# A change to a kernel

A Trainium2 kernel in Tile. Each change is traced through the code before it is run; then its result is given, and at the end why.

## The inputs

From the reference program:

~~~python
D_MODEL = 1024
BATCH = 1
SEQ = 256
DEPTH = 2
D_MIX = D_MODEL
GLA_HEADS = 4
GLA_DK = 64
GLA_DV = 128
GLA_QK = GLA_HEADS * GLA_DK
GLA_WIDTH = GLA_HEADS * GLA_DV
GLA_LOWRANK = 16
GLA_TAU = 16.0
GLA_CHUNK = 64
SSD_HEADS = 8
SSD_HEADDIM = 64
SSD_WIDTH = SSD_HEADS * SSD_HEADDIM
SSD_GROUPS = 2
SSD_STATE = 64
SSD_BC = SSD_GROUPS * SSD_STATE
SSD_CONV = 4
SSD_CONV_DIM = SSD_WIDTH + 2 * SSD_BC
SSD_CHUNK = 128
D_FF = 3584
N_EXPERTS = 8
TOP_K = 2
EPS = 1e-6
IN_SIZES = (GLA_QK, GLA_QK, GLA_WIDTH, GLA_WIDTH, GLA_LOWRANK,
            SSD_WIDTH, SSD_WIDTH, SSD_BC, SSD_BC, SSD_HEADS)
IN_SPLITS = [int(s) for s in np.cumsum(IN_SIZES)[:-1]]
D_IN_PROJ = int(sum(IN_SIZES))
kernel_name = "hybrid_gla_ssd_adaln_moe_trunk"
~~~

The reference program's inputs, by name, type and shape:

~~~text
x: float32 [1, 256, 1024]
c: float32 [1, 1024]
ada_w: float32 [2, 1024, 6144]
ada_b: float32 [2, 6144]
norm1_w: float32 [2, 1024]
w_in: float32 [2, 1024, 2840]
gla_a_w: float32 [2, 16, 256]
gla_a_b: float32 [2, 256]
gla_norm_w: float32 [2, 128]
conv_w: float32 [2, 4, 768]
conv_b: float32 [2, 768]
dt_bias: float32 [2, 8]
a_log: float32 [2, 8]
d_skip: float32 [2, 8]
ssd_norm_w: float32 [2, 512]
w_out: float32 [2, 1024, 1024]
norm2_w: float32 [2, 1024]
ffn_w_gate: float32 [1, 1024, 3584]
ffn_w_up: float32 [1, 1024, 3584]
ffn_w_down: float32 [1, 3584, 1024]
router_w: float32 [1, 1024, 8]
moe_w_gate: float32 [1, 8, 1024, 3584]
moe_w_up: float32 [1, 8, 1024, 3584]
moe_w_down: float32 [1, 8, 3584, 1024]
final_norm_w: float32 [1024]
~~~

## The kernel

This version passes the check below. Parts that the changes do not touch are left out, as marked.

~~~python
from collections import deque
from contextlib import ExitStack
import concourse.bass as bass
import concourse.tile as tile
from concourse import mybir
from concourse._compat import with_exitstack
F = mybir.dt.float32
R = mybir.dt.float32r
BF = mybir.dt.bfloat16
I32 = mybir.dt.int32
U32 = mybir.dt.uint32
AF = mybir.ActivationFunctionType
OP = mybir.AluOpType
AX = mybir.AxisListType
P = 128
D = 1024
DK = D // P
NL = 2
# ... lines 19 to 21 left out
NE = 8
EPS = 1e-6
# ... lines 24 to 28 left out
def trunk(ctx: ExitStack, tc: tile.TileContext, a: dict, out: bass.AP):
    nc = tc.nc
    pe, dve, act, pool, sp = nc.tensor, nc.vector, nc.scalar, nc.gpsimd, nc.sync
    const = ctx.enter_context(tc.tile_pool(name="const", bufs=1))
    wpool = ctx.enter_context(tc.tile_pool(name="wpool", bufs=NH))
    main = ctx.enter_context(tc.tile_pool(name="main", bufs=1))
    psum = ctx.enter_context(tc.tile_pool(name="psum", bufs=1, space=bass.MemoryType.PSUM))
    ctx.enter_context(tc.manual_schedule())
    uid = [0]
    def nm(s):
        uid[0] += 1
        return f"{s}_{uid[0]}"
    def ps_mm():
        return psum.tile([P, 512], F, name=nm("mm"), tag="mm", bufs=3)
    def ps_t():
        return psum.tile([P, 512], F, name=nm("pt"), tag="t", bufs=1)
    def ps_y():
        return psum.tile([P, 2, 512], F, name=nm("y"), tag="y", bufs=2)
    def halves_of(t):
        return slice(t * P, (t + 1) * P)
    plan = []
    state = {"dma": 0, "next": 0, "part": None, "out": 0, "hold": False}
    raws, ready, later = {}, deque(), deque()
    def w_item(view, shape):
        plan.append(("w", view, shape))
    def ada_item(l, j, i):
        plan.append(("ada", (l, j, i), [2, D]))
    def pump():
        n = sum(1 for i in raws if i >= state["next"])
        while n < RAW and state["dma"] < len(plan):
            i = state["dma"]
            kind, what, shape = plan[i]
# ... lines 61 to 63 left out
            if kind == "ada":
                l, j, k = what
                view = a["ada_w"][l, k * 256:(k + 1) * 256, j * D:(j + 1) * D].rearrange("(k p) n -> p k n", p=P)
            elif kind == "adah":
                l, j, hf, k = what
                c0 = j * D + hf * 512
                view = a["ada_w"][l, k * 512:(k + 1) * 512, c0:c0 + 512].rearrange("(k p) n -> p k n", p=P)
# ... lines 71 to 76 stand in the diff
    def split_half(r, shape, i):
        n = shape[0] // 2
        src = r[:, i * n:(i + 1) * n]
        h = wpool.tile([P, n] + shape[1:], R, name=nm("wh"), tag="wh", bufs=NH)
        act.activation(h, src, AF.Copy)
        lo = wpool.tile([P, n] + shape[1:], R, name=nm("wl"), tag="wl", bufs=NH)
        dve.tensor_tensor(lo, src, h.bitcast(F), op=OP.subtract)
        return i * n, n, h, lo
    def fill(limit=99):
        while limit and state["out"] < NH and state["next"] < len(plan):
            i = state["next"]
            kind, what, shape = plan[i]
            if kind == "bar":
                return
            r = raws[i]
            if kind == "w":
                if state["part"] is None:
                    ready.append(split_half(r, shape, 0))
                    state["part"] = 1
                    state["out"] += 1
                    limit -= 1
                    continue
                ready.append(split_half(r, shape, 1))
                state["part"] = None
                state["out"] += 1
                limit -= 1
            elif kind == "ada":
                ada_sum(*what, r)
            else:
                ada_half_sum(*what, r)
            state["next"] += 1
            del raws[i]
            pump()
    def pass_bar():
        assert plan[state["next"]][0] == "bar"
        state["next"] += 1
        pump()
        fill()
    def w_next():
        return ready.popleft()
    def w_done(n=1):
# ... lines 118 to 120 left out
        if not state["hold"]:
            fill()
    first = main.tile([P, 512], F, name="first", tag="rt", bufs=2)
    prow, brow, c_rows, jp = first[:102, 0:P], first[:96, P:256], first[:DK, 256:384], first[:, 384:512].bitcast(I32)
    sp.dma_start(c_rows, a["c"].rearrange("b (k p) -> (b k) p", p=P))
    x = main.tile([P, 2, D], F, name="x")
    for t in range(2):
        act.dma_start(x[:, t, :], a["x"][0, t * P:(t + 1) * P, :])
    pool.iota(jp, pattern=[[1, P]], base=0, channel_multiplier=-1)
    ident = const.tile([P, P], F, name="ident")
    dve.tensor_scalar(ident, jp, 0.0, None, op0=OP.is_equal)
    mhalf = const.tile([P, 8], F, name="mhalf")
    pool.memset(mhalf, -0.5)
# ... lines 134 to 140 stand in the diff
        sp.dma_start(brow, a["ada_b"].rearrange("l (s p) -> (l s) p", p=P))
        r0 = 0
        for name, n in (("norm1_w", 16), ("norm2_w", 16), ("gla_norm_w", 2), ("ssd_norm_w", 8), ("conv_b", 12)):
            sp.dma_start(prow[r0:r0 + n, :], a[name].rearrange("l (k p) -> (l k) p", p=P))
            r0 += n
        sp.dma_start(prow[r0:r0 + 48, :], a["conv_w"].rearrange("l w (k p) -> (l w k) p", p=P))
    for l in range(NL):
        pool.dma_start(sw[:, l, :, 0:16], a["w_in"][l, :, 1536:1552].rearrange("(k p) n -> p k n", p=P))
        pool.dma_start(sw[:, l, :, 16:24], a["w_in"][l, :, 2832:2840].rearrange("(k p) n -> p k n", p=P))
# ... lines 150 to 156 stand in the diff
    pcol = const.tile([P, 102], F, name="pcol")
    bcol = const.tile([P, 2, 6, DK], F, name="bcol")
    mods = const.tile([P, NL, 6, DK], F, name="mods")
    msum = const.tile([P, NL, 6, DK], F, name="msum")
    pt = ps_t()
    pe.transpose(pt[:, :DK], c_rows, ident[:DK, :DK])
    act.activation(s_col, pt[:, :DK], AF.Silu)
    tri = const.tile([P, P], F, name="tri")
    dve.tensor_scalar(tri, jp, 0.0, None, op0=OP.is_ge)
    strib = const.tile([P, P], BF, name="strib")
    dve.tensor_scalar(strib, jp, 0.0, None, op0=OP.is_gt)
    btri = const.tile([P, P], F, name="btri")
# ... lines 169 to 171 left out
    onesb = const.tile([P, P], BF, name="onesb")
    pool.memset(onesb, 1.0)
    iota_s = const.tile([P, P], F, name="iota_s")
# ... lines 175 to 178 left out
    def make_cols():
        p = ps_t()
        pe.transpose(p[:, :102], prow, ident[:102, :102])
        pe.transpose(p[:, 128:224], brow, ident[:96, :96])
        dve.tensor_copy(pcol, p[:, :102])
        dve.tensor_copy(bcol.rearrange("p l j k -> p (l j k)"), p[:, 128:224])
    wide = {}
    def mult_add(acc, w, k):
        if k == 0:
            dve.tensor_scalar(acc, w, s_col[:, k:k + 1], None, op0=OP.mult)
        else:
            dve.scalar_tensor_tensor(acc, w, s_col[:, k:k + 1], acc, op0=OP.mult, op1=OP.add)
    def ada_cols(l, j, hf):
        ks = slice(4 * hf, 4 * hf + 4)
        p = ps_t()
        for k in range(4):
            pe.transpose(p[:, k * P:(k + 1) * P], wide[l, j][:, hf, k * P:(k + 1) * P], ident)
        junk = main.tile([P, 512], F, name=nm("rt"), tag="rt", bufs=2)
        for k in range(4):
            act.activation(junk[:, k * P:(k + 1) * P], p[:, k * P:(k + 1) * P], AF.Copy,
# ... lines 199 to 208 stand in the diff
                later.popleft()()
            wide[l, j] = main.tile([P, 2, 512], F, name=nm("acc"), tag="adaacc", bufs=1)
        acc = wide[l, j].rearrange("p h n -> p (h n)")
        for kk in range(2):
            mult_add(acc, r[:, kk], 2 * i + kk)
        if i == 3:
            later.append(lambda: None)
            later.append(lambda: ada_cols(l, j, 0))
            later.append(lambda: ada_cols(l, j, 1))
    def mm3(ps, xh, xl, wh, wl, start, stop):
        pe.matmul(ps, xh, wh, start=start, stop=False)
        pe.matmul(ps, xl, wh, start=False, stop=False)
        pe.matmul(ps, xh, wl, start=False, stop=stop)
    def row_bcast(col):
        row = main.tile([P, D], F, name=nm("row"), tag="row", bufs=1)
        for hf in range(2):
            p = ps_mm()
            for k in range(4):
                kk = hf * 4 + k
                pe.matmul(p[:, k * P:(k + 1) * P], col[:, kk:kk + 1].to_broadcast([P, P]), ident,
                          start=True, stop=True)
            act.activation(row[:, hf * 512:(hf + 1) * 512], p, AF.Copy)
        return row
    def rstd(ss, n, width):
        r = main.tile([P, n], F, name=nm("rs"), tag="rs", bufs=4)
# ... lines 234 to 261 stand in the diff
                dve.tensor_scalar(tmp[:, k], src[:, k], scale[k], None, op0=OP.mult)
            else:
                act.activation(dst_h[:, k], src[:, k], AF.Identity, scale=scale[k], bias=shift[k])
                dve.tensor_scalar(tmp[:, k], src[:, k], scale[k], shift[k], op0=OP.mult, op1=OP.add)
        dve.tensor_tensor(dst_l, tmp, dst_h.bitcast(F), op=OP.subtract)
    def new_hT():
        h = main.tile([P, DK, 256], R, name=nm("hTh"), tag="hTh")
        lo = main.tile([P, DK, 256], R, name=nm("hTl"), tag="hTl")
        return h, lo
    def norm_cols(l, base, jsc, hf):
        am = main.tile([P, 4], F, name=nm("amh"), tag="amh", bufs=2)
        b0 = base + l * 8 + 4 * hf
# ... lines 274 to 293 stand in the diff
    def last_parts(k0s):
        parts = []
        for k0 in k0s:
            for _ in range(2):
# ... lines 298 to 338 stand in the diff
    cst = const.tile([P, NE], F, name="cst")
    def router_consts():
        dve.scalar_tensor_tensor(am, mods[:, 1, 4], 1.0, pcol[:, 24:32], op0=OP.add, op1=OP.mult)
        dve.tensor_tensor(rwa, rw, am[:, :, None].to_broadcast([P, DK, NE]), op=OP.mult)
        p = ps_t()
        for k in range(DK):
            pe.matmul(p[:, :NE], mods[:, 1, 3, k:k + 1].to_broadcast([P, P]), rw[:, k], start=k == 0, stop=k == 7)
        dve.tensor_copy(cst, p[:, :NE])
    def wview(l, c0, c1, k0, k1):
        return a["w_in"][l, k0 * P:k1 * P, c0:c1].rearrange("(k p) n -> p k n", p=P)
    def tok_part(ps, hT, t, part, base=0):
        k0, n, wh, wl = part
        for k in range(n):
            kk = base + k0 + k
            mm3(ps, hT[0][:, kk, halves_of(t)], hT[1][:, kk, halves_of(t)], wh[:, k], wl[:, k], kk == 0, kk == 7)
    def col_part(pss, hT, part, base=0):
        k0, n, wh, wl = part
        for ct, ps in enumerate(pss):
            cs = slice(ct * P, (ct + 1) * P)
            for k in range(n):
                kk = base + k0 + k
                mm3(ps, wh[:, k, cs], wl[:, k, cs], hT[0][:, kk], hT[1][:, kk], kk == 0, kk == 7)
    def first_t0(pss, held):
        def go(hT):
            pss.extend([ps_mm(), ps_mm()])
            for _ in range(2):
                part = w_next()
                held.append(part)
                tok_part(pss[0], hT, 0, part, 0)
        return go
    def first_rest(pss, held, hT):
        for part in held:
            tok_part(pss[1], hT, 1, part, 0)
            w_done()
        for _ in range(2):
            part = w_next()
            for t in range(2):
                tok_part(pss[t], hT, t, part, 4)
            w_done()
    def mixer(l, mp, hT, pz, held):
        swh = mp.tile([P, DK, 24], R, name=nm("swh"), tag="swh")
        swl = mp.tile([P, DK, 24], R, name=nm("swl"), tag="swl")
        def small_split():
            act.activation(swh, sw[:, l], AF.Copy)
            dve.tensor_tensor(swl, sw[:, l], swh.bitcast(F), op=OP.subtract)
        def q_parts(n, base):
            for _ in range(n):
# ... lines 386 to 404 stand in the diff
                    for t in range(2):
# ... lines 406 to 411 stand in the diff
            small_split()
        else:
            small_split()
# ... lines 415 to 434 stand in the diff
        pool.memset(qep, 0.0)
        xin = mp.tile([P, 6, 259], F, name=nm("xin"), tag="xm", bufs=1)
        pool.memset(xin[:, :, 0:3], 0.0)
        att = []
        for t in range(2):
            z_t = mp.tile([P, 4, P], F, name=nm("attm"), tag=f"attm{t}")
            pool.memset(z_t, 0.0)
            att.append(z_t)
# ... lines 443 to 445 left out
        for c in range(3):
            z_t = mp.tile([P, 4, P], F, name=nm("spad"), tag=f"spad{c}")
            pool.memset(z_t, 0.0)
            s_pad.append(z_t)
        s_ssd = mp.tile([P, 512], F, name=nm("sssd"), tag="sssd")
        pool.memset(s_ssd, 0.0)
# ... lines 452 to 459 stand in the diff
            pe.matmul(pl[:, t * 256:(t + 1) * 256], alrT[:, halves_of(t)], gaw[:, l], start=True, stop=True)
        la = mp.tile([P, 2, 256], F, name=nm("la"), tag="a2", bufs=4)
        lf = la.rearrange("p t d -> p (t d)")
        dta = mp.tile([P, 2, 8], F, name=nm("dta"), tag="dta")
        act.activation(dta, dtt, AF.Abs)
        act.activation(dta, dta, AF.Exp, scale=-1.0)
        act.activation(dta, dta, AF.Ln, bias=ones[:, 0:1])
        act.activation(lf, pl, AF.Abs)
        act.activation(lf, lf, AF.Exp, scale=-1.0)
        act.activation(lf, lf, AF.Ln, bias=ones[:, 0:1])
        dve.scalar_tensor_tensor(dtt, dtt, 0.0, dta, op0=OP.max, op1=OP.add)
        dve.tensor_tensor(dta, dtt, negA[:, l][:, None, :].to_broadcast([P, 2, 8]), op=OP.mult)
        dve.scalar_tensor_tensor(lf, pl, 0.0, lf, op0=OP.min, op1=OP.subtract)
        q_parts(2 if l else 1, 4)
        qkT = mp.tile([P, 4, 256], F, name=nm("qkT"), tag="q4", bufs=2)
        for j in range(2):
            act.activation(qkT[:, 2 * j:2 * j + 2], pq[j][:, :, :256], AF.Copy)
        px = [ps_y(), ps_y()]
        def x_part(base):
            col_part([px[ct // 2][:, ct % 2, :256] for ct in range(4)], hT, w_next(), base)
            w_done()
        x_part(0)
        pb = ps_mm()
        pbv = pb.rearrange("p (d t) -> p d t", d=2)
        for dt_ in range(2):
            for t in range(2):
                pe.matmul(pbv[:, dt_, halves_of(t)], la[:, t, halves_of(dt_)], btri, start=True, stop=True)
        pcum = ps_t()
# ... lines 488 to 495 left out
        act.activation(enb, pbv, AF.Exp, scale=-1.0)
# ... lines 497 to 506 left out
        for dt_ in range(2):
            for c in range(3):
                cs = slice(c * 64, (c + 1) * 64)
# ... lines 510 to 549 left out
        pv = [ps_mm(), ps_mm()]
        ees = []
        def v_part(ps, base):
            part = w_next()
# ... lines 554 to 585 left out
        mg = mp.tile([P, 2, D], F, name=nm("mg"), tag="xm", bufs=1)
# ... lines 587 to 596 left out
        def contrib(c, p):
# ... lines 598 to 600 left out
            for dt_ in range(2):
                for b in range(2):
                    ps_ = slice(b * 64, (b + 1) * 64)
                    src = p[ps_, dt_ * 256 + b * P:dt_ * 256 + (b + 1) * P]
# ... lines 605 to 619 left out
            junk = main.tile([P, 4, P], F, name=nm("rt"), tag="rt", bufs=2)
# ... lines 621 to 639 left out
        for t in range(2):
            gm = mp.tile([P, 2, P], F, name=nm("gm"), tag="gm", bufs=1)
# ... lines 642 to 666 left out
        def ssd_norm(t):
            yt = yts[t]
            dve.tensor_tensor(yt, yt, sz[:, t], op=OP.mult)
            ss = mp.tile([P, 1], F, name=nm("yss"), tag="yss", bufs=2)
            act.activation(mg[:, t, 512:1024], yt, AF.Square, accum_out=ss)
            r = rstd(ss, 1, 512.0)
            dve.tensor_scalar(mg[:, t, 512:1024], yt, r, None, op0=OP.mult)
        pst = ps_t()
        pe.matmul(pst, btok, xdl, start=True, stop=True)
        for g in range(2):
            ps_ = slice(g * 64, (g + 1) * 64)
            act.activation(s_ssd[ps_, g * 256:(g + 1) * 256], pst[ps_, g * 256:(g + 1) * 256], AF.Copy)
# ... lines 679 to 681 left out
        pyi = ps_mm()
        pe.matmul(pyi, xc[:, 5, halves_of(1)], s_ssd, start=True, stop=True)
        yi = mp.tile([P, 512], F, name=nm("yi"), tag="a2", bufs=4)
        dve.tensor_tensor(yi.rearrange(h8, h=8), pyi.rearrange(h8, h=8),
                          ecum[:, 1, :, None].to_broadcast([P, 8, 64]), op=OP.mult)
        dve.tensor_tensor(yts[1], yts[1], yi, op=OP.add)
# ... lines 688 to 690 left out
        sg = mp.tile([P, 2, 512], F, name=nm("sg"), tag="sg")
        for t in range(2):
            act.activation(sg[:, t], pg[t], AF.Silu)
        gla_out(1, ps_mm())
        mT = new_hT()
# ... lines 696 to 702 stand in the diff
            dve.tensor_tensor(mg[:, t, 0:512], mg[:, t, 0:512], sg[:, t], op=OP.mult)
        g1 = row_bcast(mods[:, l, 2])
        py = [ps_y(), ps_y()]
        for i in range(4):
            k, n, wh, wl = w_next()
            for t in range(2):
                down_part(py, t, mT, (4 + 2 * (i // 2) + k, wh, wl), i == 0, False)
# ... lines 710 to 712 left out
        return py, g1, mT
    def glu(fp, hT, nt, ys, c0=0, at=None, tail=False, first=None):
        pend = None
        none = lambda c, pos: None
        at = at or none
        def product(c):
            pss = [ps_mm() for _ in range(nt)]
            for i in range(4):
                k0, n, wh, wl = w_next()
                for t in range(nt):
                    tok_part(pss[t], hT, t, (k0, n, wh, wl), 4 * (i // 2))
                w_done()
            return pss
        def transp(hs, ths, t):
            p = ps_t()
            for k in range(4):
                pe.transpose(p[:, k * P:(k + 1) * P], hs[t][:, k * P:(k + 1) * P], ident)
            pv = p.rearrange("p (k t) -> p k t", k=4)
# ... lines 731 to 736 left out
        def down(c, ths):
            for i in range(4):
                k, n, wh, wl = w_next()
# ... lines 740 to 771 left out
        for hf in range(2):
            for _ in range(2):
                k0, n, wh, wl = w_next()
# ... lines 775 to 797 left out
    def moe(mo, ys, row, mT):
        l = 1
        acc = mo.tile([P, 2, D], F, name="acc")
        fnw = mo.tile([P, D], F, name="fnw")
        pool.dma_start(fnw, dram(a["final_norm_w"], 0, [[0, P], [1, D]]))
        xnh = mo.tile([P, 2, D], R, name="xnh")
        xnl = mo.tile([P, 2, D], R, name="xnl")
        lgT = mo.tile([NE, 256], F, name="lgT")
        lg = mo.tile([P, 2, 8], F, name="lg")
        mx = mo.tile([P, 2, 8], F, name="mx")
        ix = mo.tile([P, 2, 8], U32, name="ix")
        ixf = mo.tile([P, 2, 8], F, name="ixf")
        oh = mo.tile([P, 2, 2, 8], F, name="oh")
        pr = mo.tile([P, 2, 2], F, name="pr")
        m = mo.tile([P, 2, 8], F, name="m")
        mb = mo.tile([P, 2, 8], BF, name="mb")
        gates = mo.tile([P, 2, 8], F, name="gates")
        pos = mo.tile([P, 2, 8], F, name="pos")
        cnt = mo.tile([P, 8], F, name="cnt")
# ... lines 817 to 849 stand in the diff
            pe.transpose(p[:, t * 8:(t + 1) * 8], lgT[:, halves_of(t)], ident[:NE, :NE])
        for t, r in enumerate((r0, r1)):
            dve.scalar_tensor_tensor(lg[:, t], p[:, t * 8:(t + 1) * 8], r, cst, op0=OP.mult, op1=OP.add)
        for t in range(2):
            dve.max(mx[:, t], lg[:, t])
# ... lines 855 to 857 left out
        for t in range(2):
            dve.tensor_tensor(oh[:, t], iota_s[:, None, :8].to_broadcast([P, 2, 8]),
                              ixf[:, t, 0:2, None].to_broadcast([P, 2, 8]), op=OP.is_equal)
        dve.tensor_tensor(mb, oh[:, :, 0], oh[:, :, 1], op=OP.add)
        pp = ps_mm()
        pe.matmul(pp[:, 0:8], strib, mb[:, 0], start=True, stop=True)
        pe.matmul(pp[:, 8:16], strib, mb[:, 1], start=True, stop=False)
        pe.matmul(pp[:, 8:16], onesb, mb[:, 0], start=False, stop=True)
# ... lines 866 to 872 stand in the diff
            dve.tensor_reduce(cmx, cnt, axis=AX.X, op=OP.max)
            dve.tensor_scalar(cmi, cmx, float(-P), 0.0, op0=OP.add, op1=OP.max)
            for t in range(2):
                dve.tensor_tensor(pr[:, t, 1:2], mx[:, t, 1:2], mx[:, t, 0:1], op=OP.subtract)
            act.activation(pr[:, :, 1:2], pr[:, :, 1:2], AF.Exp)
            dve.tensor_scalar(pr[:, :, 0:1], pr[:, :, 1:2], 1.0, None, op0=OP.add)
            dve.reciprocal(pr[:, :, 0:1], pr[:, :, 0:1])
            dve.tensor_tensor(pr[:, :, 1:2], pr[:, :, 1:2], pr[:, :, 0:1], op=OP.mult)
            for t in range(2):
                dve.tensor_scalar(gates[:, t], oh[:, t, 0], pr[:, t, 0:1], None, op0=OP.mult)
                dve.scalar_tensor_tensor(gates[:, t], oh[:, t, 1], pr[:, t, 1:2], gates[:, t], op0=OP.mult, op1=OP.add)
        xgh = main.tile([P, 2, DK, P], R, name="xgh", tag="hTh")
        xgl = main.tile([P, 2, DK, P], R, name="xgl", tag="hTl")
        def slots(e, base):
            pm = mo.tile([P, 2, P], R, name=nm("pm"), tag="pm", bufs=2)
            if base:
                sl = mo.tile([P, 2], F, name=nm("sl"), tag="sl", bufs=2)
                dve.tensor_scalar(sl, pos[:, :, e], float(-base), None, op0=OP.add)
# ... lines 891 to 894 left out
        def gather(e, pm, hf):
            p = ps_mm()
            for k in range(4):
                kk = hf * 4 + k
                for i, src in enumerate((xnh, xnl)):
# ... lines 900 to 902 left out
            ks = slice(4 * hf, 4 * hf + 4)
# ... lines 904 to 906 left out
        def slots_T(pm):
            pT = mo.tile([P, 2, P], R, name=nm("pT"), tag="pT", bufs=2)
            p = ps_t()
            for t in range(2):
                pe.transpose(p[:, t * P:(t + 1) * P], pm[:, t].bitcast(F), ident)
            dve.tensor_copy(pT, p[:, :256].rearrange("p (t s) -> p t s", t=2))
            return pT
        def y_split(y, hf, row=None):
            yh = mo.tile([P, 512], R, name=nm("yh"), tag="yh", bufs=2)
            yl = mo.tile([P, 512], R, name=nm("yl"), tag="yl", bufs=2)
            src = y[:, hf]
            if row is not None:
                src = main.tile([P, 512], F, name=nm("rt"), tag="rt", bufs=2)
                dve.tensor_tensor(src, y[:, hf], row[:, hf * 512:(hf + 1) * 512], op=OP.mult)
            act.activation(yh, src, AF.Copy)
            dve.tensor_tensor(yl, src, yh.bitcast(F), op=OP.subtract)
            return yh, yl
        def combine(e, pT, yhl, hf, first, dst):
            hs = slice(hf * 512, (hf + 1) * 512)
            for t in range(2):
                p = ps_mm()
# ... lines 928 to 930 left out
                if first:
                    dve.tensor_scalar(dst[:, t, hs], p, g, None, op0=OP.mult)
                else:
                    dve.scalar_tensor_tensor(dst[:, t, hs], p, g, dst[:, t, hs], op0=OP.mult, op1=OP.add)
        def combine_x(e, pT, y):
            for hf in range(2):
                combine(e, pT, y_split(y, hf, g2), hf, False, x)
# ... lines 938 to 950 stand in the diff
            for hf in range(2):
# ... lines 952 to 961 stand in the diff
        pT = slots_T(pm)
        state["hold"] = False
        fill()
        g2 = None
        prev = None
        for e in range(NE):
            y = ps_y()
            nxt = {}
            def at(c, where):
# ... lines 971 to 973 left out
                if e == 0 and (c, where) == (1, "g"):
                    g2 = row_bcast(mods[:, l, 5])
                if prev is not None:
# ... lines 977 to 980 left out
                    if (c, where) == (0, "u"):
                        combine(pe_, ppT, nxt["y0"], 0, pe_ == 0, acc)
                    if (c, where) == (1, "g"):
                        combine(pe_, ppT, nxt["y1"], 1, pe_ == 0, acc)
                if e + 1 < NE:
# ... lines 986 to 993 left out
                elif (c, where) in ((2, "g"), (3, "g")):
                    t = c - 2
                    for hf in range(2):
                        hs = slice(hf * 512, (hf + 1) * 512)
                        dve.tensor_tensor(acc[:, t, hs], acc[:, t, hs], g2[:, hs], op=OP.mult)
                        dve.tensor_tensor(x[:, t, hs], x[:, t, hs], acc[:, t, hs], op=OP.add)
            glu(mo, (xgh[:, e % 2], xgl[:, e % 2]), 1, [y], at=at)
# ... lines 1001 to 1003 left out
        finish()
        wg, wu, wd = a["moe_w_gate"][0], a["moe_w_up"][0], a["moe_w_down"][0]
        over = nc.values_load(cmi[0:1, 0:1], min_val=0, max_val=P)
        with tc.If(over > 0):
            for e in range(NE):
# ... lines 1009 to 1012 left out
                y = ps_y()
                first_item = len(plan)
# ... lines 1015 to 1017 left out
                fill()
                glu(mo, (xgh[:, e % 2], xgl[:, e % 2]), 1, [y])
                combine_x(e, pT, y)
            finish()
    ada_rest = deque((l, j, i) for l in range(NL) for j in range(6) for i in range(4) if l or j > 1)
    def ada_next():
        if ada_rest:
            ada_item(*ada_rest.popleft())
# ... lines 1026 to 1036 stand in the diff
                for i in range(2):
                    w_item(wview(l, c0, c1, 4 * i, 4 * i + 4), [4, 512])
        if l == 0:
            ada_next()
        for i in range(2):
# ... lines 1042 to 1052 left out
        for k0 in (4, 6, 0, 2):
            w_item(a["w_out"][l, k0 * P:(k0 + 2) * P, :].rearrange("(k p) n -> p k n", p=P), [2, D])
            if l == 0 and k0 >= 4:
                ada_next()
                if k0 == 6:
# ... lines 1058 to 1065 left out
        if cnt_[0] % 3 != 2:
            ada_next()
    glu_items(a["ffn_w_gate"][0], a["ffn_w_up"][0], a["ffn_w_down"][0], 2, each)
    assert not ada_rest, len(ada_rest)
    mixer_items(1)
# ... lines 1071 to 1077 stand in the diff
        py, g1, mT = mixer(0, mp, None, [], [])
    with tc.tile_pool(name="ffn", bufs=1) as fp:
        pss, held = [], []
        hT = handoff(py, g1, mT, (0, 2), (0, 16, 4, 3), first_t0(pss, held))
        ys = [ps_y(), ps_y()]
        g2 = [None]
        def at(c, where):
            if (c, where) == (6, "g"):
                g2[0] = row_bcast(mods[:, 0, 5])
        ths = glu(fp, hT, 2, ys, first=(pss, held), at=at)
        while later:
            later.popleft()()
        pz, held = [], []
        hT = handoff(ys, g2[0], ths, (0, 2), (1, 0, 1, 0), first_t0(pz, held))
    with tc.tile_pool(name="mix1", bufs=1) as mp:
        py, g1, mT = mixer(1, mp, hT, pz, held)
    with tc.tile_pool(name="moe", bufs=1) as mo:
        moe(mo, py, g1, mT)
_INS = ["x", "c", "ada_w", "ada_b", "norm1_w", "w_in", "gla_a_w", "gla_a_b", "gla_norm_w", "conv_w", "conv_b",
# ... lines 1097 to 1113 left out
~~~

## The check

Each version is built for the chip and then run in the instruction-level simulator with its race detector on. The run must end, and the outputs must be finite and agree with the reference within bounds. A version can fail by a data race, a semaphore race, a deadlock, NaN or inf, wrong values, a read of memory that it has not written, or a refusal by the build. The simulator fills memory that was never written with NaN and refuses most reads of bytes that still belong to an earlier tile. Tile gives a tile its slot at its first write; tiles of one tag take their slots in the order in which the code first writes them, while other ready work may be reordered; a deadlock over slots is found when the kernel is built.

## Change 1, to the kernel above

~~~diff
--- before.py
+++ after.py
@@ -71,6 +71,8 @@
             else:
                 view = what
             r = wpool.tile([P] + shape, F, name=nm("raw"), tag="raw", bufs=RAW)
+            if i == 2:
+                small_loads()
             sp.dma_start(r, view)
             raws[i] = r
             n += 1
@@ -134,7 +136,8 @@
     ones = const.tile([P, 1], F, name="ones")
     pool.memset(ones, 1.0)
     dtb = const.tile([P, 3, NL, 8], F, name="dtb")
-    gaw = const.tile([17, NL, 256], F, name="gaw")
+    gaw = const.tile([25, NL, 256], F, name="gaw")
+    pool.memset(gaw, 0.0)
     rw = const.tile([P, DK, NE], F, name="rw")
     sw = const.tile([P, NL, DK, 24], F, name="sw")
     def small_loads():
@@ -150,7 +153,7 @@
     for i, name in enumerate(("dt_bias", "a_log", "d_skip")):
         pool.dma_start(dtb[:, i], dram(a[name], 0, [[0, P], [8, NL], [1, 8]]))
     pool.dma_start(gaw[0:16], a["gla_a_w"].rearrange("l r d -> r l d"))
-    pool.dma_start(gaw[16:17], a["gla_a_b"].rearrange("l (o d) -> o l d", o=1))
+    pool.dma_start(gaw[24:25], a["gla_a_b"].rearrange("l (o d) -> o l d", o=1))
     pool.dma_start(rw, a["router_w"][0].rearrange("(k p) e -> p k e", p=P))
     s_col = const.tile([P, DK], F, name="s_col")
     negA = const.tile([P, NL, 8], F, name="negA")
@@ -199,10 +202,33 @@
                            accum_out=msum[:, l, j, 4 * hf + k:4 * hf + k + 1])
         dve.tensor_tensor(mods[:, l, j, ks], msum[:, l, j, ks], bcol[:, l, j, ks], op=OP.add)
     def ada_half_sum(l, j, hf, i, r):
-        if (hf, i) == (0, 0):
-            wide[l, j] = main.tile([P, 2, 512], F, name=nm("acch"), tag=("adaacc", "row")[j], bufs=1)
-        for kk in range(4):
-            mult_add(wide[l, j][:, hf], r[:, kk], 4 * i + kk)
+        if j:
+            if i == 0:
+                wide[l, j, hf] = ps_y()
+            acc = wide[l, j, hf][:1, 0]
+            for kk in range(4):
+                k = 4 * i + kk
+                pe.matmul(acc, s_col[:, k:k + 1], r[:, kk], start=k == 0, stop=k == 7)
+            if i == 1:
+                row = main.tile([P, 512], F, name=nm("rt"), tag="rt", bufs=2)
+                act.activation(row[0:1], acc, AF.Copy)
+                wide[l, j, hf] = row
+        else:
+            if (hf, i) == (0, 0):
+                wide[l, j] = main.tile([P, 2, 512], F, name=nm("acch"), tag="adaacc", bufs=1)
+            for kk in range(4):
+                mult_add(wide[l, j][:, hf], r[:, kk], 4 * i + kk)
+    def ada_half_cols(l, hf):
+        ks = slice(4 * hf, 4 * hf + 4)
+        p = ps_t()
+        for k in range(4):
+            cs = slice(k * P, (k + 1) * P)
+            pe.matmul(p[:, k:k + 1], wide[l, 1, hf][0:1, cs], ones[0:1], start=True, stop=True)
+        for k in range(4):
+            cs = slice(k * P, (k + 1) * P)
+            pe.matmul(p[:, 4 + k:5 + k], wide[l, 0][:, hf, cs], ones, start=True, stop=True)
+        for j in range(2):
+            dve.tensor_tensor(mods[:, l, 1 - j, ks], p[:, 4 * j:4 * j + 4], bcol[:, l, 1 - j, ks], op=OP.add)
     def ada_sum(l, j, i, r):
         if i == 0:
             while later:
@@ -234,28 +260,29 @@
         dve.tensor_scalar(r, ss, 1.0 / width, EPS, op0=OP.mult, op1=OP.add)
         pool.tensor_tensor(r, r, mhalf[:, 0:n], op=OP.pow)
         return r
-    def rms_scale(t):
-        xn = main.tile([P, D], F, name=nm("xn"), tag="xn", bufs=2)
+    def row_stats(t):
+        work = main.tile([P, 640], F, name=nm("xn"), tag="xn", bufs=2)
         ss = main.tile([P, 2], F, name=nm("ss"), tag="ss", bufs=2)
-        for hf in range(2):
-            hs = slice(hf * 512, (hf + 1) * 512)
-            act.activation(xn[:, hs], x[:, t, hs], AF.Square, accum_out=ss[:, hf:hf + 1])
-        r = main.tile([P, 1], F, name=nm("rs"), tag="rs", bufs=4)
-        dve.tensor_scalar(r, ss[:, 0:1], 1.0 / D, EPS, op0=OP.mult, op1=OP.add)
-        dve.scalar_tensor_tensor(r, ss[:, 1:2], 1.0 / D, r, op0=OP.mult, op1=OP.add)
-        pool.tensor_tensor(r, r, mhalf[:, 0:1], op=OP.pow)
-        return xn, r
-    def normalise(t, xn, r):
-        dve.tensor_scalar(xn, x[:, t], r, None, op0=OP.mult)
-    def residual(y, row, t):
-        for hf in range(2):
-            hs = slice(hf * 512, (hf + 1) * 512)
-            tmp = main.tile([P, 512], F, name=nm("rt"), tag="rt", bufs=2)
-            dve.tensor_tensor(tmp, y[:, hf], row[:, hs], op=OP.mult)
-            dve.tensor_tensor(x[:, t, hs], x[:, t, hs], tmp, op=OP.add)
+        def sq(hf):
+            act.activation(work[:, P:], x[:, t, hf * 512:(hf + 1) * 512], AF.Square, accum_out=ss[:, hf:hf + 1])
+        def finish():
+            r = main.tile([P, 1], F, name=nm("rs"), tag="rs", bufs=4)
+            dve.tensor_scalar(r, ss[:, 0:1], 1.0 / D, EPS, op0=OP.mult, op1=OP.add)
+            dve.scalar_tensor_tensor(r, ss[:, 1:2], 1.0 / D, r, op0=OP.mult, op1=OP.add)
+            pool.tensor_tensor(r, r, mhalf[:, 0:1], op=OP.pow)
+            return r
+        def diag(r):
+            dve.tensor_scalar(work[:, :P], ident, r, None, op0=OP.mult)
+            return work[:, :P]
+        return sq, finish, diag
+    def residual(y, row, t, hf):
+        hs = slice(hf * 512, (hf + 1) * 512)
+        tmp = main.tile([P, 512], F, name=nm("rt"), tag="rt", bufs=2)
+        dve.tensor_tensor(tmp, y[:, hf], row[:, hs], op=OP.mult)
+        dve.tensor_tensor(x[:, t, hs], x[:, t, hs], tmp, op=OP.add)
     def split_cols(dst_h, dst_l, src, scale, shift=None):
         n = len(scale)
-        tmp = main.tile([P, n, P], F, name=nm("sct"), tag="rt", bufs=2)
+        tmp = main.tile([P, n, src.shape[-1]], F, name=nm("sct"), tag="rt", bufs=2)
         for k in range(n):
             if shift is None:
                 act.activation(dst_h[:, k], src[:, k], AF.Copy, scale=scale[k])
@@ -274,20 +301,24 @@
         dve.scalar_tensor_tensor(am, mods[:, l, jsc, 4 * hf:4 * hf + 4], 1.0, pcol[:, b0:b0 + 4],
                                  op0=OP.add, op1=OP.mult)
         return am
-    def transpose4(src, hf, ps=ps_mm):
-        p = ps()
+    def transpose4(src, hf, p):
         for k in range(4):
             kk = 4 * hf + k
             pe.transpose(p[:, k * P:(k + 1) * P], src[:, kk * P:(kk + 1) * P], ident)
+        return p.rearrange("p (k t) -> p k t", k=4)
+    def norm_T(t, hf, dg, p):
+        for k in range(4):
+            kk = 4 * hf + k
+            pe.matmul(p[:, k * P:(k + 1) * P], x[:, t, kk * P:(kk + 1) * P], dg, start=True, stop=True)
         return p.rearrange("p (k t) -> p k t", k=4)
     def norm_split(pv, hT, t, hf, am, sh):
         ts_ = halves_of(t)
         ks = slice(4 * hf, 4 * hf + 4)
         split_cols(hT[0][:, ks, ts_], hT[1][:, ks, ts_], pv, [am[:, k:k + 1] for k in range(4)],
                    [sh[:, 4 * hf + k:4 * hf + k + 1] for k in range(4)])
-    def down_part(ys, t, xT, part, first, last):
+    def down_part(ys, t, xT, part, first, last, hfs=(0, 1)):
         k, wh, wl = part
-        for hf in range(2):
+        for hf in hfs:
             hs = slice(hf * 512, (hf + 1) * 512)
             mm3(ys[t][:, hf], xT[0][:, k, halves_of(t)], xT[1][:, k, halves_of(t)], wh[:, 0, hs], wl[:, 0, hs],
                 first, last)
@@ -298,41 +329,46 @@
                 k, n, wh, wl = w_next()
                 parts.append((k0 + k, wh, wl))
         return parts
-    def t0_pass(ys, xT, parts):
-        for hf in range(2):
-            hs = slice(hf * 512, (hf + 1) * 512)
-            for i, (k, wh, wl) in enumerate(parts):
-                mm3(ys[0][:, hf], xT[0][:, k, :P], xT[1][:, k, :P], wh[:, 0, hs], wl[:, 0, hs],
-                    False, i == len(parts) - 1)
     def handoff(ys, row, xT, k0s, norm, t0_work):
         l, base, jsc, jsh = norm
-        parts = last_parts(k0s)
         ams = [norm_cols(l, base, jsc, hf) for hf in range(2)]
         sh = mods[:, l, jsh]
+        parts = last_parts(k0s)
         state["hold"] = True
-        t0_pass(ys, xT, parts)
-        residual(ys[0], row, 0)
-        xn0, r0 = rms_scale(0)
-        normalise(0, xn0, r0)
-        hT = []
+        sq0, fin0, diag0 = row_stats(0)
+        sq1, fin1, diag1 = row_stats(1)
+        for hf in range(2):
+            for i, part in enumerate(parts):
+                down_part(ys, 0, xT, part, False, i == 3, (hf,))
+            residual(ys[0], row, 0, hf)
+            sq0(hf)
+        dg0 = diag0(fin0())
         for i, part in enumerate(parts):
-            if i == 3:
-                pv = [transpose4(xn0, hf) for hf in range(2)]
-            down_part(ys, 1, xT, part, False, i == 3)
+            down_part(ys, 1, xT, part, False, i == 3, (0,))
+        residual(ys[1], row, 1, 0)
+        sq1(0)
+        for i, part in enumerate(parts):
+            down_part(ys, 1, xT, part, False, i == 3, (1,))
             w_done()
-            if i < 2:
-                fill(1)
+            if i == 0:
+                pv = [norm_T(0, 0, dg0, ps_t())]
+            if i == 1:
+                pv.append(norm_T(0, 1, dg0, ps_mm()))
         hT = new_hT()
         norm_split(pv[0], hT, 0, 0, ams[0], sh)
-        residual(ys[1], row, 1)
-        xn1, r1 = rms_scale(1)
+        fill(1)
         norm_split(pv[1], hT, 0, 1, ams[1], sh)
-        normalise(1, xn1, r1)
+        residual(ys[1], row, 1, 1)
+        sq1(1)
+        r1 = fin1()
+        fill(1)
+        dg1 = diag1(r1)
         state["hold"] = False
+        t0_work(hT)
         fill()
-        t0_work(hT)
+        p = ps_y()
         for hf in range(2):
-            norm_split(transpose4(xn1, hf), hT, 1, hf, ams[hf], sh)
+            norm_split(norm_T(1, hf, dg1, p[:, hf]), hT, 1, hf, ams[hf], sh)
         return hT
     am = const.tile([P, DK], F, name="am")
     rwa = const.tile([P, DK, NE], F, name="rwa")
@@ -386,19 +422,31 @@
                 col_part([pq[ct // 2][:, ct % 2, :256] for ct in range(4)], hT, w_next(), base)
                 w_done()
         if l == 0:
-            xns = [rms_scale(t) for t in range(2)]
+            dgs = []
             for t in range(2):
-                normalise(t, *xns[t])
+                sq, fin, diag = row_stats(t)
+                sq(0)
+                sq(1)
+                dgs.append(diag(fin()))
             hT = new_hT()
             for i in range(2):
+                pv = []
+                for ps in (ps_mm, ps_t):
+                    if pv:
+                        ada_half_cols(0, i)
+                    p = ps().rearrange("p (k t) -> p k t", k=2)
+                    for k in range(2):
+                        kk = 4 * i + 2 * len(pv) + k
+                        for t in range(2):
+                            pe.matmul(p[:, k, halves_of(t)], x[:, t, kk * P:(kk + 1) * P], dgs[t], start=True, stop=True)
+                    pv.append(p)
+                am = norm_cols(0, 0, 1, i)
                 for j in range(2):
-                    ada_cols(0, j, i)
-                am = norm_cols(0, 0, 1, i)
-                for t in range(2):
-                    norm_split(transpose4(xns[t][0], i, ps_t if i else ps_mm), hT, t, i, am, mods[:, 0, 0])
+                    k0 = 4 * i + 2 * j
+                    split_cols(hT[0][:, k0:k0 + 2], hT[1][:, k0:k0 + 2], pv[j], [am[:, 2 * j + k:2 * j + k + 1] for k in range(2)],
+                               [mods[:, 0, 0, k0 + k:k0 + k + 1] for k in range(2)])
                 if i == 0:
                     pz.extend([ps_mm(), ps_mm()])
-                    pq = [ps_y(), ps_y()]
                 pass_bar()
                 for _ in range(2):
                     part = w_next()
@@ -406,6 +454,7 @@
                         tok_part(pz[t], hT, t, part, 4 * i)
                     w_done()
                 if i == 0:
+                    pq = [ps_y(), ps_y()]
                     q_parts(2, 0)
             act.activation(negA, dtb[:, 1], AF.Exp)
             dve.tensor_scalar(negA, negA, -1.0, None, op0=OP.mult)
@@ -415,20 +464,14 @@
             first_rest(pz, held, hT)
             pq = [ps_y(), ps_y()]
         psw = ps_t()
-        for t in range(2):
-            for k in range(DK):
-                mm3(psw[:, t * 32:t * 32 + 24], hT[0][:, k, halves_of(t)], hT[1][:, k, halves_of(t)],
-                    swh[:, k], swl[:, k], k == 0, k == 7)
-        pswv = psw[:, :64].rearrange("p (t n) -> p t n", t=2)
-        alr = mp.tile([P, 2, 16], F, name=nm("alr"), tag="alr")
-        dve.tensor_copy(alr, pswv[:, :, 0:16])
-        dtt = mp.tile([P, 2, 8], F, name=nm("dtt"), tag="dtt")
-        dve.tensor_tensor(dtt, pswv[:, :, 16:24], dtb[:, 0, l][:, None, :].to_broadcast([P, 2, 8]), op=OP.add)
+        for k in range(DK):
+            mm3(psw[:24, :256], swh[:, k], swl[:, k], hT[0][:, k], hT[1][:, k], k == 0, k == 7)
+        alrT = mp.tile([25, 256], F, name=nm("alrT"), tag="gm", bufs=1)
+        pool.memset(alrT, 1.0)
+        dve.tensor_copy(alrT[0:24, :], psw[:24, :256])
         sz = mp.tile([P, 2, 512], F, name=nm("sz"), tag="sz")
         for t in range(2):
             act.activation(sz[:, t], pz[t], AF.Silu)
-        alrT = mp.tile([17, 256], F, name=nm("alrT"), tag="gm", bufs=1)
-        pool.memset(alrT, 1.0)
         kep = mp.tile([P, 4, 256], F, name=nm("kep"), tag="q4", bufs=2)
         pool.memset(kep, 0.0)
         qep = mp.tile([P, 2, 3, P], F, name=nm("qep"), tag="qep")
@@ -452,8 +495,10 @@
         q_parts(1 if l else 0, 0)
         p = ps_mm()
         for t in range(2):
-            pe.transpose(p[:16, t * P:(t + 1) * P], alr[:, t], ident)
-        dve.tensor_copy(alrT[0:16, :], p[0:16, :256])
+            pe.transpose(p[:, t * 32:t * 32 + 24], alrT[0:24, halves_of(t)], ident[:24, :24])
+        dtt = mp.tile([P, 2, 8], F, name=nm("dtt"), tag="dtt")
+        dve.tensor_tensor(dtt, p[:, :64].rearrange("p (t n) -> p t n", t=2)[:, :, 16:24],
+                          dtb[:, 0, l][:, None, :].to_broadcast([P, 2, 8]), op=OP.add)
         q_parts(1, 0 if l else 4)
         pl = ps_t()
         for t in range(2):
@@ -696,7 +741,7 @@
         def merged_T(t, k0):
             ts_ = halves_of(t)
             cols = [pc(34, l, 4, k) if k0 else pc(32, l, 1, 0) for k in range(4)]
-            split_cols(mT[0][:, k0:k0 + 4, ts_], mT[1][:, k0:k0 + 4, ts_], transpose4(mg[:, t], k0 // 4), cols)
+            split_cols(mT[0][:, k0:k0 + 4, ts_], mT[1][:, k0:k0 + 4, ts_], transpose4(mg[:, t], k0 // 4, ps_mm()), cols)
         for t in range(2):
             merged_T(t, 4)
         for t in range(2):
@@ -817,33 +862,48 @@
         cmx = mo.tile([P, 1], F, name="cmx")
         cmi = mo.tile([P, 1], I32, name="cmi")
         shc = mods[:, l, 3]
+        xT = mo.tile([P, DK, 256], F, name="xT", tag="xT")
+        plg = []
+        def logits(t):
+            for kk in range(DK):
+                pe.matmul(plg[0][:NE, halves_of(t)], rwa[:, kk], xT[:, kk, halves_of(t)], start=kk == 0, stop=kk == 7)
         parts = last_parts((0, 2))
         state["hold"] = True
-        t0_pass(ys, mT, parts)
-        residual(ys[0], row, 0)
-        xn0, r0 = rms_scale(0)
-        xT = mo.tile([P, DK, 256], F, name="xT")
+        sq0, fin0, _ = row_stats(0)
+        sq1, fin1, _ = row_stats(1)
+        for hf in range(2):
+            for i, part in enumerate(parts):
+                down_part(ys, 0, mT, part, False, i == 3, (hf,))
+            residual(ys[0], row, 0, hf)
+            sq0(hf)
+        r0 = fin0()
         for i, part in enumerate(parts):
-            if i == 2:
-                pv = [transpose4(x[:, 0], hf) for hf in range(2)]
-            down_part(ys, 1, mT, part, False, i == 3)
+            down_part(ys, 1, mT, part, False, i == 3, (0,))
+        residual(ys[1], row, 1, 0)
+        sq1(0)
+        act.activation(xnh[:, 0], x[:, 0], AF.Copy, scale=r0)
+        for i, part in enumerate(parts):
+            down_part(ys, 1, mT, part, False, i == 3, (1,))
             w_done()
             if i < 2:
-                fill(1)
-        act.activation(xT[:, 0:4, 0:P], pv[0], AF.Copy)
-        act.activation(xT[:, 4:8, 0:P], pv[1], AF.Copy)
-        residual(ys[1], row, 1)
-        xn1, r1 = rms_scale(1)
-        pv = [transpose4(x[:, 1], hf) for hf in range(2)]
-        act.activation(xT[:, 0:4, P:256], pv[0], AF.Copy)
-        dve.tensor_copy(xT[:, 4:8, P:256], pv[1])
-        plg = ps_t()
-        for kk in range(DK):
-            pe.matmul(plg[:NE, :256], rwa[:, kk], xT[:, kk], start=kk == 0, stop=kk == 7)
-        for t, (xn, r) in enumerate(((xn0, r0), (xn1, r1))):
-            normalise(t, xn, r)
-            act.activation(xnh[:, t], xn, AF.Copy)
-        dve.tensor_tensor(xnl[:, 0], xn0, xnh[:, 0].bitcast(F), op=OP.subtract)
+                pv = transpose4(x[:, 0], i, (ps_t if i else ps_mm)())
+                act.activation(xT[:, 4 * i:4 * i + 4, 0:P], pv, AF.Copy)
+        residual(ys[1], row, 1, 1)
+        sq1(1)
+        dve.scalar_tensor_tensor(xnl[:, 0], x[:, 0], r0, xnh[:, 0].bitcast(F), op0=OP.mult, op1=OP.subtract)
+        r1 = fin1()
+        plg.append(ps_mm())
+        logits(0)
+        p = ps_y()
+        for hf in range(2):
+            pv = transpose4(x[:, 1], hf, p[:, hf])
+            if hf:
+                dve.tensor_copy(xT[:, 4:8, P:256], pv)
+            else:
+                act.activation(xT[:, 0:4, P:256], pv, AF.Copy)
+        logits(1)
+        plg = plg[0]
+        act.activation(xnh[:, 1], x[:, 1], AF.Copy, scale=r1)
         dve.tensor_copy(lgT, plg[:NE, :256])
         p = ps_mm()
         for t in range(2):
@@ -866,7 +926,7 @@
         pe.matmul(pp[:, 16:24], onesb, mb[:, 0], start=True, stop=False)
         pe.matmul(pp[:, 16:24], onesb, mb[:, 1], start=False, stop=True)
         dve.tensor_tensor(m, oh[:, :, 0], oh[:, :, 1], op=OP.add)
-        dve.tensor_tensor(xnl[:, 1], xn1, xnh[:, 1].bitcast(F), op=OP.subtract)
+        dve.scalar_tensor_tensor(xnl[:, 1], x[:, 1], r1, xnh[:, 1].bitcast(F), op0=OP.mult, op1=OP.subtract)
         dve.tensor_copy(pos, pp[:, 0:16].rearrange("p (t e) -> p t e", t=2))
         def make_gates():
             dve.tensor_copy(cnt, pp[:, 16:24])
@@ -938,13 +998,13 @@
         def finish():
             ss = mo.tile([P, 2, 2], F, name=nm("fss"), tag="fss")
             r = mo.tile([P, 2], F, name=nm("fr"), tag="fr")
-            xf = [main.tile([P, D], F, name=nm("xf"), tag="xn", bufs=2) for _ in range(2)]
+            xf = mo.tile([P, 2, D], F, name=nm("xf"), tag="xT")
             for hf in range(2):
                 hs = slice(hf * 512, (hf + 1) * 512)
                 for t in range(2):
                     junk = main.tile([P, 512], F, name=nm("rt"), tag="rt", bufs=2)
                     act.activation(junk, x[:, t, hs], AF.Square, accum_out=ss[:, t, hf:hf + 1])
-                    dve.tensor_tensor(xf[t][:, hs], x[:, t, hs], fnw[:, hs], op=OP.mult)
+                    dve.tensor_tensor(xf[:, t, hs], x[:, t, hs], fnw[:, hs], op=OP.mult)
             dve.tensor_tensor(r, ss[:, :, 0], ss[:, :, 1], op=OP.add)
             dve.tensor_scalar(r, r, 1.0 / D, EPS, op0=OP.mult, op1=OP.add)
             pool.tensor_tensor(r, r, mhalf[:, 0:2], op=OP.pow)
@@ -952,10 +1012,10 @@
                 for t in range(2):
                     hs = slice(hf * 512, (hf + 1) * 512)
                     if t:
-                        act.activation(xf[t][:, hs], xf[t][:, hs], AF.Copy, scale=r[:, t:t + 1])
+                        act.activation(xf[:, t, hs], xf[:, t, hs], AF.Copy, scale=r[:, t:t + 1])
                     else:
-                        dve.tensor_scalar(xf[t][:, hs], xf[t][:, hs], r[:, t:t + 1], None, op0=OP.mult)
-                    sp.dma_start(out[0, t * P:(t + 1) * P, hs], xf[t][:, hs])
+                        dve.tensor_scalar(xf[:, t, hs], xf[:, t, hs], r[:, t:t + 1], None, op0=OP.mult)
+                    sp.dma_start(out[0, t * P:(t + 1) * P, hs], xf[:, t, hs])
         pm = slots(0, 0)
         for hf in range(2):
             gather(0, pm, hf)
@@ -1026,11 +1086,18 @@
     def mixer_items(l):
         if l == 0:
             for hf in range(2):
-                for j in range(2):
+                if hf == 0:
                     for i in range(2):
-                        plan.append(("adah", (0, j, hf, i), [4, 512]))
+                        for j in (1, 0):
+                            plan.append(("adah", (0, j, hf, i), [4, 512]))
                 plan.append(("bar", None, None))
+                if hf == 0:
+                    for i in range(2):
+                        plan.append(("adah", (0, 1, 1, i), [4, 512]))
                 w_item(wview(l, 1552, 2064, 4 * hf, 4 * hf + 4), [4, 512])
+                if hf == 0:
+                    for i in range(2):
+                        plan.append(("adah", (0, 0, 1, i), [4, 512]))
                 w_item(wview(l, 0, 512, 4 * hf, 4 * hf + 4), [4, 512])
         else:
             for c0, c1 in ((1552, 2064), (0, 512)):
@@ -1071,7 +1138,6 @@
     for e in range(NE):
         glu_items(a["moe_w_gate"][0, e], a["moe_w_up"][0, e], a["moe_w_down"][0, e], 1)
     pump()
-    small_loads()
     fill()
     make_cols()
     with tc.tile_pool(name="mix0", bufs=1) as mp:
~~~

### Trace

1. The hunks, in order.
- `pump` calls `small_loads()` when `i == 2`, and the later call goes.
- `gaw` grows to 25 rows with a memset, and the bias row moves from 16 to 24.
- `ada_half_sum` for j=1 accumulates on PE in a `ps_y` bank, then copies to a tag `rt` row. `ada_half_cols` makes columns in `ps_t`.
- `row_stats` (tag `xn`, 640 wide) replaces `rms_scale`/`normalise`. `residual` works per half, and `split_cols` takes its width from `src`.
- `norm_T` multiplies by a diagonal, `transpose4` receives its PSUM, and `down_part` gains `hfs`.
- `handoff` is reordered and takes a `ps_y` at the end.
- Mixer, layer 0: new norm loop, and `pq` is created later. The small projection is produced transposed in `psw[:24, :256]`.
- `moe`: new order, `plg` in `mm`, `xf` in tag `xT`.
- `mixer_items(0)`: new plan order.

2. Does `small_loads` run once and before its readers? `state["dma"]` passes 2 once. Plan items 0 to 3 are all `adah`, so item 2 reaches the `raw` line. The initial `fill()` consumes all four, so item 2 has been pumped by then whatever RAW is. `make_cols()` follows and is the first reader of `prow` and `brow`. The DMAs write `first`, whose `c_rows` and `jp` are other columns. Closed.

3. Plan order against the bars. The plan is (1,0,0),(0,0,0),(1,0,1),(0,0,1) as (j,hf,i), bar, (1,1,0),(1,1,1), z item, (0,1,0),(0,1,1), q item, bar, z, q. The initial `fill()` stops at the first bar, and `pass_bar()` with i=0 finds it. Two z halves are then taken and `q_parts(2, 0)` takes two q halves, so every item up to the second bar has been processed. `ada_half_cols(0, 1)` in trip i=1 stands before the second `pass_bar`, and both of its sources were traced before q. The assert holds.

4. The accumulation: k = 4*i+kk, with `start` at k=0 and `stop` at k=7, into `[:1, 0]` of its own tile. Could another `start=True` clear its bits between trips? The PSUM page of the Trainium skill limits that clear to one bank, and no other live tile shares this bank. Closed. The ACT copy fills only `row[0:1]`, and the later matmul reads only `[0:1, cs]`, so unwritten partitions are not read.

5. Values in `ada_half_cols`. Columns 0..3 are the K=1 products of the row with `ones[0:1]`, which gives the j=1 vector in column form. Columns 4..7 sum `wide[0,0][:, hf]` over partitions. The last loop sends columns 0..3 to `mods[..., 1]` and 4..7 to `mods[..., 0]`, each with its own `bcol`. The index swap is right. Each matmul is one-shot, so clearing bits in the bank loses nothing.

6. Slots of `rt` (two). The order of first writes is: `first` A, row hf0 B, tmp(i0,j0) A, tmp(i0,j1) B, row hf1 A, tmp(i1,j0) B, tmp(i1,j1) A. `make_cols` is the last printed reader of `first` and precedes the first tmp. Row hf0 is read by `ada_half_cols(0, 0)` before either tmp. Row hf1 is read before tmp(i1,j1). No cycle. Constants built in lines left out might read `jp`, but they stand before `make_cols`.

7. PSUM in the first mixer. `mm`: p, pz0, pz1, then p of i=1 reuses the first slot, which `split_cols` has read. `t`: the `make_cols` tile, then `ada_half_cols`, then the second p, each read before the next is written. `y`: hf0, hf1, then the two `pq`. Here the ACT copy of hf1 precedes `pq`. `adaacc` is next written by `ada_sum` after the second bar, when `wide[0,0]` is finished with.

8. Norm arithmetic. `norm_T` gives x-chunk transposed times diag(r): out[d,t] = x[t,d]·r[t], which is right. The diagonal uses `work[:, :P]`, while `sq` writes `work[:, P:]`, 512 wide. Both layer-0 diagonals stay live in the two `xn` slots, and nothing else takes that tag there. `split_cols` with [P,2,256] makes a 512-element tmp, the same size as before.

9. `handoff`. ys[0] gets all four parts per half, stop at i==3, then ys[1] likewise. `w_done` runs four times in the last loop only. `norm_T(0, 0)` uses `ps_t`. A later `fill(1)` may run `ada_cols`, which also needs `ps_t`, but `norm_split(pv[0])` precedes it. `t0_work` now runs before `fill()`: are two halves ready? Each `fill(1)` carries on past ada items until it has made one half, and four were freed, so two exist. `hT` shares tag `hTh` with `mT`, but is first written after the last `down_part` is issued.

10. The final `ps_y` in `handoff`: both ys have been read by `residual` by then, so it takes the slot of ys[0]. The next `ps_y` pair takes ys[1]'s slot and then this one. `mm` holds pv[1] plus two from `first_t0`, three in all. PE waits for hT token half 0, which DVE and ACT produce without needing the later PE work. No cycle.

11. The small projection. `swh[:, k]` [128,24] is stationary and hT [128,256] moving, giving [24,256]. `alrT` is set to one, then rows 0..23 are overwritten, so row 24 stays one. Rows 16..23 meet zero rows of `gaw`, and row 24 meets the bias. The memset of `gaw` and both DMAs into it are ordered by Tile. The memset starts at partition 0, and the write at partition 24 is by DMA. The transposes fill columns 0..23 and 32..55, and `dtt` reads 16..23 of each, so nothing unwritten is touched.

12. `moe`. `logits(0)` and `logits(1)` use disjoint columns of one bank. The second start clears bits only after the first group has ended, and its data stay. `xnl` = x·r − xnh, formed before x is altered. `p = ps_y()` follows the last read of ys[1]. `logits` refers to `plg[0]`; the rebinding `plg = plg[0]` comes after its last call. With no `fill(1)` here, nothing calls `w_next` until `fill()` after `slots_T`.

13. `xf` is [P,2,1024] float32, 8192 bytes, as is `xT` [P,8,256]. `xT` is last read by `logits(1)`, and a second `finish` waits for the first one's output DMAs. `xn` shrinks, so space does not tighten.

14. Whether an omitted line still names `rms_scale`, `normalise` or `alr` cannot be seen; every printed caller is changed. The riskiest new access is row hf1 in `rt`, which is held past the first `pass_bar` and closed by `ada_half_cols(0, i)` ahead of the second tmp. No fault was found, so the forecast is a pass.

Verdict before the run: it passes the check (chance of passing: 85 in 100).

### Result

The version passed the check.

## Why change 1 passed

A near version deadlocked:

~~~text
DeadlockException: Deadlock detected!
Tile y_49_302 (needed by I-315, InstMatmult from kernel.py::243) is waiting for a slot of tag 'y' of pool 'psum' (bufs=2); all of that tag's slots are held by y_33_232, y_48_301.
Tile raw_60_395 (needed by I-396, InstDMACopy from kernel.py::76) is waiting for a slot of tag 'raw' of pool 'wpool' (bufs=6); all of that tag's slots are held by raw_34_237, raw_35_243, raw_40_253, raw_41_259, raw_42_265, raw_47_275.
If the tiles on a line above must be live at the same time, raise bufs= for their tag or give some of them another tag.
  line 1173, in kernel: with tile.TileContext(nc) as tc:
~~~

From that version to this one:

~~~diff
--- before.py
+++ after.py
@@ -210,4 +210,8 @@
                 k = 4 * i + kk
                 pe.matmul(acc, s_col[:, k:k + 1], r[:, kk], start=k == 0, stop=k == 7)
+            if i == 1:
+                row = main.tile([P, 512], F, name=nm("rt"), tag="rt", bufs=2)
+                act.activation(row[0:1], acc, AF.Copy)
+                wide[l, j, hf] = row
         else:
             if (hf, i) == (0, 0):
@@ -217,15 +221,13 @@
     def ada_half_cols(l, hf):
         ks = slice(4 * hf, 4 * hf + 4)
-        p = wide[l, 1, hf]
-        row = main.tile([P, 512], F, name=nm("rt"), tag="rt", bufs=2)
-        act.activation(row[0:1], p[0:1, 0], AF.Copy)
+        p = ps_t()
         for k in range(4):
             cs = slice(k * P, (k + 1) * P)
-            pe.matmul(p[:, 1, k:k + 1], row[0:1, cs], ones[0:1], start=True, stop=True)
+            pe.matmul(p[:, k:k + 1], wide[l, 1, hf][0:1, cs], ones[0:1], start=True, stop=True)
         for k in range(4):
             cs = slice(k * P, (k + 1) * P)
-            pe.matmul(p[:, 1, 4 + k:5 + k], wide[l, 0][:, hf, cs], ones, start=True, stop=True)
+            pe.matmul(p[:, 4 + k:5 + k], wide[l, 0][:, hf, cs], ones, start=True, stop=True)
         for j in range(2):
-            dve.tensor_tensor(mods[:, l, 1 - j, ks], p[:, 1, 4 * j:4 * j + 4], bcol[:, l, 1 - j, ks], op=OP.add)
+            dve.tensor_tensor(mods[:, l, 1 - j, ks], p[:, 4 * j:4 * j + 4], bcol[:, l, 1 - j, ks], op=OP.add)
     def ada_sum(l, j, i, r):
         if i == 0:
@@ -431,4 +433,6 @@
                 pv = []
                 for ps in (ps_mm, ps_t):
+                    if pv:
+                        ada_half_cols(0, i)
                     p = ps().rearrange("p (k t) -> p k t", k=2)
                     for k in range(2):
@@ -437,5 +441,4 @@
                             pe.matmul(p[:, k, halves_of(t)], x[:, t, kk * P:(kk + 1) * P], dgs[t], start=True, stop=True)
                     pv.append(p)
-                ada_half_cols(0, i)
                 am = norm_cols(0, 0, 1, i)
                 for j in range(2):
~~~

The riskiest place is the two-slot `y` tag in layer 0 of the mixer. The j=1 sums for hf=1 open a `ps_y` tile inside the first `pass_bar()`. Soon after, `pq = [ps_y(), ps_y()]` needs both slots, so the sum's tile must be released first. `act.activation(row[0:1], acc, AF.Copy)` under `if i == 1` reads it out right after the last accumulation, ahead of `q_parts(2, 0)`.

The near version kept the tile as `p = wide[l, 1, hf]` and read it only in `ada_half_cols`. For hf=1 that call comes in the next trip, behind the q matmuls. Its message has `y_49_302` waiting for a matmul while `y_33_232` and `y_48_301` hold the slots. Likely 48 and 49 are the `pq` pair, created back to back, and 33 the hf=1 sum. The raw tile's wait is likely a consequence.

The columns now go to `ps_t()`, a tag with one slot. So the call moved in front of the second `p`: placed after it, that `p` would hold the slot until `split_cols`, which needs the columns (not run). The rule, that a slot is freed only after the tile's last access, is the builder's, as the message shows.

On a chip. No chip run of this version is shown, and a pass in the simulator leaves that open.

The trace in hindsight. Step 7 bears on it: "the ACT copy of hf1 precedes `pq`", and with the columns in `ps_t()` that copy is the `y` tile's last access, where in the near version the last access came behind the q matmuls. Its order for `t`, `ada_half_cols` before the second `p`, and step 6's order for `rt` also hold. The recounts agree: 8192 bytes for `xf` and for `xT`, 512 elements for the tmp, and three `mm` tiles in `handoff`. Step 6 rested partly on left-out lines that might read `jp`, and step 14 on unseen callers of the removed names; the pass settles both for the build and the simulator.

To carry over. When an accumulator moves into a PSUM tag with few slots, find its last reader in issue order. Check that this reader stands ahead of the next tiles of that tag, and check the tag its result moves to in the same way.
